# A change to a kernel

A Trainium2 kernel in raw Bass. Each change is traced through the code before it is run; then its result is given, and at the end why.

## The inputs

From the reference program:

~~~python
D_MODEL = 1024
BATCH = 1
SEQ = 512
DEPTH = 2
CHUNK = 64
N_EVEN = (DEPTH + 1) // 2
N_ODD = DEPTH // 2
GLA_HEADS = 4
GLA_DK = 64
GLA_DV = 128
GLA_GATE_RANK = 16
GLA_TAU = 16.0
SWA_Q_HEADS = 8
SWA_KV_HEADS = 2
SWA_HEAD_DIM = 64
SWA_WINDOW = 128
SWA_WINDOW_CHUNKS = SWA_WINDOW // CHUNK
ROPE_THETA = 10000.0
GDN_HEADS = 8
GDN_DK = 128
GDN_DV = 128
CONV_K = 4
CONV_CH = 2 * GDN_HEADS * GDN_DK + GDN_HEADS * GDN_DV
D_FF = ((8 * D_MODEL + 3 * 256 - 1) // (3 * 256)) * 256
ALPHA = (2 * DEPTH) ** 0.25
BETA_INIT = (8 * DEPTH) ** -0.25
LN_EPS = 1e-5
RMS_EPS = 1e-6
EVEN_WIDTHS = (GLA_HEADS * GLA_DK, GLA_HEADS * GLA_DK, GLA_HEADS * GLA_DV, GLA_GATE_RANK,
               GLA_HEADS * GLA_DV, SWA_Q_HEADS * SWA_HEAD_DIM, SWA_KV_HEADS * SWA_HEAD_DIM,
               SWA_KV_HEADS * SWA_HEAD_DIM)
EVEN_IN = sum(EVEN_WIDTHS)
EVEN_MIX = GLA_HEADS * GLA_DV + SWA_Q_HEADS * SWA_HEAD_DIM
ODD_WIDTHS = (CONV_CH, GDN_HEADS, GDN_HEADS, GDN_HEADS * GDN_DV)
def setup_inputs(seed: int = 0) -> dict:
    key = jax.random.key(seed)
    ks = jax.random.split(key, 24)
    f32 = jnp.float32
    nrm = lambda kk, shape, scale: jax.random.normal(kk, shape, f32) * scale
    dt0 = jnp.exp(jax.random.uniform(ks[10], (N_ODD, GDN_HEADS), f32, math.log(1e-3), math.log(1e-1)))
    return {
        'x': nrm(ks[0], (BATCH, SEQ, D_MODEL), 1.0),
        'ev_w_in': nrm(ks[1], (N_EVEN, D_MODEL, EVEN_IN), D_MODEL ** -0.5),
        'ev_gla_w_a2': nrm(ks[2], (N_EVEN, GLA_GATE_RANK, GLA_HEADS * GLA_DK), GLA_GATE_RANK ** -0.5),
        'ev_gla_b_a': nrm(ks[3], (N_EVEN, GLA_HEADS * GLA_DK), 0.1),
        'ev_gla_norm_g': 1.0 + nrm(ks[4], (N_EVEN, GLA_HEADS * GLA_DV), 0.02),
        'ev_swa_sinks': nrm(ks[5], (N_EVEN, SWA_Q_HEADS), 1.0),
        'ev_w_out': nrm(ks[6], (N_EVEN, EVEN_MIX, D_MODEL), BETA_INIT * EVEN_MIX ** -0.5),
        'od_w_in': nrm(ks[7], (N_ODD, D_MODEL, ODD_IN), D_MODEL ** -0.5),
        'od_conv_w': nrm(ks[8], (N_ODD, CONV_K, CONV_CH), CONV_K ** -0.5),
        'od_a_log': jnp.log(jax.random.uniform(ks[9], (N_ODD, GDN_HEADS), f32, 1.0, 16.0)),
        'od_dt_bias': dt0 + jnp.log(-jnp.expm1(-dt0)),
        'od_norm_g': 1.0 + nrm(ks[11], (N_ODD, GDN_DV), 0.02),
        'od_w_out': nrm(ks[12], (N_ODD, ODD_MIX, D_MODEL), BETA_INIT * ODD_MIX ** -0.5),
        'ffn_w_gate': nrm(ks[13], (DEPTH, D_MODEL, D_FF), D_MODEL ** -0.5),
        'ffn_w_up': nrm(ks[14], (DEPTH, D_MODEL, D_FF), D_MODEL ** -0.5),
        'ffn_w_down': nrm(ks[15], (DEPTH, D_FF, D_MODEL), BETA_INIT * D_FF ** -0.5),
        'ln1_g': 1.0 + nrm(ks[16], (DEPTH, D_MODEL), 0.02),
        'ln1_b': nrm(ks[17], (DEPTH, D_MODEL), 0.02),
        'ln2_g': 1.0 + nrm(ks[18], (DEPTH, D_MODEL), 0.02),
        'ln2_b': nrm(ks[19], (DEPTH, D_MODEL), 0.02),
    }
def setup_inputs(seed=0):
    import zlib
    import numpy as np
    out = dict(_drawn_inputs(seed))
    spreads = {}
    factors = {'ev_gla_w_a2': 3.332,
     'ev_gla_b_a': 8.0,
     'ev_gla_norm_g': 8.0,
     'ev_swa_sinks': 8.0,
     'od_norm_g': 67.017}
    for name, (base, spread) in spreads.items():
        noise = np.random.default_rng([zlib.crc32(name.encode()), seed]).standard_normal(out[name].shape)
        drawn = base * np.exp(spread * noise) if base else spread * noise
        out[name] = jnp.asarray(drawn.astype(out[name].dtype))
    for name, factor in factors.items():
        out[name] = (out[name] * factor).astype(out[name].dtype)
    return out
~~~

## The kernel

This version passes the check below. Parts that the changes do not touch are left out, as marked.

~~~python
from contextlib import ExitStack
import numpy as np
import concourse.bass as bass
from concourse import mybir
F32 = mybir.dt.float32
F32R = mybir.dt.float32r
I32 = mybir.dt.int32
ALU = mybir.AluOpType
ACT = mybir.ActivationFunctionType
AX = mybir.AxisListType.X
P = 128
D = 1024
SEQ = 512
NT = SEQ // P
KD = D // P
CH = 64
NC = SEQ // CH
# ... lines 18 to 22 left out
GH, GDK, GDV, GRANK, TAU = 4, 64, 128, 16, 16.0
# ... lines 24 to 30 left out
GK0 = GQ0 + GH * GDK
GV0 = GK0 + GH * GDK
GA0 = GV0 + GH * GDV
GR0 = GA0 + GRANK
SQ0 = GR0 + GH * GDV
SKV0 = SQ0 + QH * HD
OQ0, OK0, OV0 = 0, D, 2 * D
BA0 = CONV_CH
OG0 = BA0 + 2 * GDN_H
WCOLS = 2048
LEVELS = (32, 64)
# ... lines 42 to 49 stand in the diff
    eye32 = (i[:, None] % SB == j[None, :]).astype(np.float32)
    neg32 = np.where(j[None, :] < i[:, None] % SB, 0.0, NEG).astype(np.float32)
    own32 = (i[:, None] // SB == np.arange(P // SB)[None, :]).astype(np.float32)
    spans = []
    for lv in LEVELS:
        last = i // (2 * lv) * (2 * lv) + lv - 1
        lo, hi = np.minimum(i, last), np.maximum(i, last)
        spans.append(((i[:, None] > lo[None, :]) & (i[:, None] <= hi[None, :])).astype(np.float32))
    small = np.concatenate([own32, ones32, eye32, neg32] + spans, 1)
    inv = np.float32(10000.0) ** (-np.arange(RH, dtype=np.float32) / np.float32(RH))
    ang = np.arange(SEQ, dtype=np.float32)[:, None] * inv[None, :]
    rope = np.stack([np.cos(ang), np.sin(ang)], 1).astype(np.float32)
    rope = rope.reshape(NT, P, 2 * RH).transpose(1, 0, 2).reshape(P, -1)
    keep = np.broadcast_to((np.arange(SEQ) % CH != 0).astype(np.float32), (P, SEQ))
    return {
        "c_eye": np.eye(P, dtype=np.float32),
        "c_upto": upto,
        "c_odd": np.ascontiguousarray(np.concatenate([(neg_t == 0.0).astype(np.float32), neg_t], 1)),
        "c_rope": np.ascontiguousarray(rope),
        "c_keep": np.ascontiguousarray(keep),
        "c_small": np.ascontiguousarray(small),
    }
def weight_plan(A):
# ... lines 73 to 94 left out
    add_tm(("gv",), ev, KD, GV0, 512)
    add_tm(("gr",), ev, KD, GR0, 512)
    for half in range(2):
        add_tm(("mix", 0, half), A["ev_w_out"][0], KD, half * 512, 512)
    ffn(0)
    for part, c0 in ((1, OK0), (0, OQ0), (2, OV0)):
        for n in range(0, KD, 2):
            add(("conv", part * KD + n), od, 0, KD, c0 + n * P, 256)
    for half in range(2):
        add_tm(("og", half), od, KD, OG0 + half * 512, 512)
    for half in range(2):
        add_tm(("mix", 1, half), A["od_w_out"][0], KD, half * 512, 512)
# ... lines 107 to 109 left out
ROWS32_AT = 8
GRAM_FROM, QGRAM_FROM = 2, 11
BLOCKS_AT, ROWS_FROM = 12, 13
CONV_ORDER = [part * KD + n for part in (1, 0, 2) for n in range(KD)]
# ... lines 114 to 121 stand in the diff
    tiles = range(NT)
    def ln(i):
        u.extend(("xT", i, k) for k in range(KD))
    def ffn(layer):
# ... lines 126 to 128 left out
            u.extend(("down", layer, half, t) for t in tiles)
    u += [("sq", t) for t in tiles] + [("skv", t) for t in tiles] + [("const", 0), ("const", 1)]
    u += [("gq", 0), ("gq", 1), ("gk", 0), ("gk", 1), ("ga",)]
    for t in tiles:
# ... lines 133 to 143 stand in the diff
    ln(2)
    for i, n in enumerate(CONV_ORDER):
        u.append(("conv", n))
        if i == 1:
            u.append(("ba_fm",))
# ... lines 149 to 158 left out
    for t in tiles:
        def filler(place):
            return [FILLERS[t, place]] if (t, place) in FILLERS else []
        def both(*names):
            return [(name, t, hg) for name in names for hg in range(2)]
# ... lines 164 to 172 stand in the diff
        u += both("o", "u") if t else both("u", "o")
        u += both("kv") if t < NT - 1 else []
    u += TAIL_FILLERS[1] + [("oT", 1, NT - 1, 0), ("oT", 1, NT - 1, 1)]
    u += [("mix", 1, half, t) for half in range(2) for t in tiles if ("mix", 1, half, t) not in FILLED]
    ln(3)
    ffn(1)
# ... lines 179 to 185 stand in the diff
        elif key == FILLERS[0, -1]:
            ring, turn = [0, 1, 2, 3, 6, 7, 4, 5], 0
        if key in held:
            b = held[key]
# ... lines 190 to 195 left out
def trunk_kernel(nc, A, out):
# ... lines 197 to 203 left out
    with ctx:
        base = (nc.sbuf_base + 63) // 64 * 64
        here = [base]
        def sb(name, shape, dt=F32, at=None):
            size = (int(np.prod(shape[1:])) * 4 + 31) // 32 * 32
            off = here[0] if at is None else at
            if at is None:
                here[0] += size
            assert off + size <= nc.sbuf_usable_end, (name, off + size)
            return nc.alloc_sbuf_tensor_at(name, shape, dt, offset=off)
# ... lines 214 to 254 left out
        g_mu = sb("g_mu", [P, GH])
        g_var = sb("g_var", [P, GH])
        ARENA = here[0]
        q_pad = sb("q_pad", [P, GH, SEQ])
        g_q = sb("g_q", [P, 2, SEQ])
        g_k = sb("g_k", [P, 2, SEQ])
# ... lines 261 to 263 left out
        g_v = sb("g_v", [P, NT, GH * GDV])
        g_r_at = here[0]
        g_r = sb("g_r", [P, NT, GH * GDV])
        warm = sb("warm", [P, SEQ], F32R, at=g_r_at)
        g_ga = sb("g_ga", [P, SEQ])
        g_a2 = sb("g_a2", [P, GH * GDK])
# ... lines 270 to 278 stand in the diff
        s_v = sb("s_v", [P, NT, KVH * HD])
        s_vsh = sb("s_vsh", [P, NT, KVH * HD])
        s_qT = sb("s_qT", [P, QH // 2, SEQ])
        s_kT = sb("s_kT", [P, 2 * KVH, CH + SEQ])
# ... lines 283 to 297 left out
        qkv = sb("qkv", [P, 3 * KD, SEQ])
# ... lines 299 to 308 left out
        ba_fm = sb("ba_fm", [P, SEQ], at=here[0])
# ... lines 310 to 347 left out
        def bank(key):
            return banks[slot[key][0]]
        def full(e, key):
            if e is nc.vector or e is nc.scalar:
                e.drain()
            e.wait_ge(bank_full[slot[key][0]], slot[key][1] + 1)
        def taken(e, key):
            e.wait_ge(bank_taken[slot[key][0]], slot[key][1] + 1)
        def take(ins, key):
            ins.then_inc(bank_taken[slot[key][0]], 1)
# ... lines 358 to 370 left out
        def low_part_there(e, i, k):
            e.wait_ge(s[("x_lo_even", "x_lo_odd")[k % 2]], KD // 2 * i + k // 2 + 1)
# ... lines 373 to 412 left out
        tile_cols = [slice(t * P, (t + 1) * P) for t in range(NT)]
# ... lines 414 to 516 left out
        def _(pool):
# ... lines 518 to 522 left out
            def low_parts(i):
                for k in range(1, KD, 2):
                    pool.wait_ge(s["x_hi_ready"], KD * i + k + 1)
# ... lines 526 to 529 left out
            pool.memset(s_kT[:, :, 0:CH], 0.0).then_inc(zeroed, 1)
            pool.memset(q_pad[:, :, :], 0.0).then_inc(zeroed, 1)
            pool.memset(g_at[:, :, :], 0.0).then_inc(zeroed, 1)
# ... lines 533 to 619 left out
        def _(act):
            steps = [0]
            split = [0]
            def link(ins):
                steps[0] += 1
                ins.then_inc(s["act_step"], 1)
                act.wait_ge(s["act_step"], steps[0])
# ... lines 627 to 636 left out
            def round_x(i):
                for k in range(KD):
                    taken(act, ("xT", i, k))
                    act.activation(x_hi[:, k, :], f_ab[:, k % 4, :], ACT.Copy).then_inc(s["x_hi_ready"], 1)
# ... lines 641 to 648 left out
                    act.activation(x_hi[:, 4 * i:4 * i + 4, tile_cols[t]], fm4(("oT", layer, t, i)),
                                   ACT.Copy).then_inc(s["o_hi_ready"], 1)
# ... lines 651 to 672 left out
            def round_first(k):
                act.wait_ge(x_fm_landed[k], 16)
                act.activation(x_hi[:, k, :], x_fm[:, k, :], ACT.Copy).then_inc(s["x_hi_ready"], 1)
# ... lines 676 to 691 left out
            act.dma_start(s_vsh[CH:P, :, :], s_v[0:CH, :, :]).then_inc(s["sv_shifted"], 16)
            act.dma_start(s_vsh[0:CH, 1:NT, :], s_v[CH:P, 0:NT - 1, :]).then_inc(s["sv_shifted"], 16)
# ... lines 694 to 702 left out
            take(act.activation(g_ga[:, :], bank(("ga",))[:, :], ACT.Copy), ("ga",))
            split_to(first_block[("gv",)] + 1)
            for t in range(NT):
                full(act, ("qT", t))
                take(act.activation(s_qT[:, :, tile_cols[t]], fm4(("qT", t)), ACT.Copy), ("qT", t))
                full(act, ("kT", t))
                take(act.activation(s_kT[:, :, CH + t * P:CH + (t + 1) * P], fm4(("kT", t)), ACT.Copy), ("kT", t))
# ... lines 710 to 718 left out
            split_to(first_block[("gr",)])
            for t in range(NT):
                full(act, ("gv", t))
                take(act.activation(g_v[:, t, :], bank(("gv", t))[:, :], ACT.Copy), ("gv", t))
            split_to(first_block[("gr",)] + 1)
            for t in range(NT):
                full(act, ("kd", t))
                take(act.activation(g_kdt[:, :, :], bank(("kd", t))[:, 0:2 * P].rearrange("p (k n) -> p k n", k=2),
                                    ACT.Copy), ("kd", t))
                for g in range(KVH):
# ... lines 729 to 742 stand in the diff
                   .then_inc(s["o_rstd"], 1)
                if t:
                    round_o(0, t - 1)
            round_o(0, NT - 1)
            split_to(first_block[("mix", 0, 1)])
            full(act, ("mix", 0, 0, NT - 1))
# ... lines 749 to 753 left out
            split_to(first_block[("conv", KD)])
            layer_norm(2)
            split_to(first_block[("conv", KD)] + 1)
# ... lines 757 to 761 left out
            def silu_conv(i):
                n = CONV_ORDER[i]
                taken(act, ("conv", n))
                act.activation(qkv[:, n, :], conv_acc(i), ACT.Silu).then_inc(s["conv_silu"], 1)
            for i, n in enumerate(CONV_ORDER):
                split_to(first_block[("conv", n - n % 2)] + 1)
                full(act, ("conv", n))
                act.activation(conv_acc(i), bank(("conv", n))[:, :], ACT.Copy,
# ... lines 770 to 794 left out
                if i == BLOCKS_AT:
                    act.wait_ge(s["a32_out"], 16)
                    act.wait_ge(s["x_affine"], 4 * NT)
                    for q in range(P // SB):
                        rows = slice(q * SB, (q + 1) * SB)
# ... lines 800 to 815 left out
            def filler(t, place):
                name = FILLERS.get((t, place))
                if name is not None and name[0] == "og":
                    full(act, name)
                    take(act.activation(gate_s[:, name[2], name[1] * 512:(name[1] + 1) * 512], bank(name)[:, :],
                                        ACT.Silu), name)
# ... lines 822 to 876 left out
        def _(dve):
            steps = [0]
            def link(ins):
                steps[0] += 1
                ins.then_inc(s["dve_step"], 1)
                dve.wait_ge(s["dve_step"], steps[0])
            def k4(key):
                return bank(key)[:, :].rearrange("p (k n) -> p k n", k=4)
            def across(col, n):
                return col.unsqueeze(2).broadcast_to([col.shape[0], col.shape[1], n])
            def over_heads(mat, heads):
                return mat.unsqueeze(1).broadcast_to([mat.shape[0], heads, mat.shape[1]])
            def round_x(i):
                gcol = 32 * ((i + 1) % 2) + 8 * ((i - 1) // 2)
                def low(k):
                    dve.wait_ge(s["x_hi_ready"], KD * i + k + 1)
# ... lines 893 to 903 left out
            def round_o(layer, t):
                for i in range(2):
                    dve.wait_ge(s["o_hi_ready"], 2 * (NT * layer + t) + i + 1)
                    cols = x_hi[:, 4 * i:4 * i + 4, tile_cols[t]].bitcast(F32)
                    take(dve.tensor_tensor(x_lo[:, 4 * i:4 * i + 4, tile_cols[t]], k4(("oT", layer, t, i)), cols,
                                           ALU.subtract), ("oT", layer, t, i))
# ... lines 910 to 941 left out
            def add_sublayer(i, group, layer, half, t):
                key = (group, layer, half, t)
                if i > 1:
                    dve.wait_ge(s["x_affine"], 2 * NT * (i - 2) + 2 * (t + 1))
                else:
                    dve.wait_ge(s["x_landed"], 16)
                full(dve, key)
                cols = x_tm[:, t, half * 512:(half + 1) * 512]
                take(dve.scalar_tensor_tensor(cols, cols, ALPHA, bank(key)[:, :], ALU.mult, ALU.add), key)
                taken(dve, key)
                dve.bn_stats(stats[:, t, half, :], cols).then_inc(s["half_stats"], 1)
# ... lines 953 to 964 left out
            for k in range(KD):
# ... lines 966 to 970 left out
                dve.wait_ge(s["x_hi_ready"], k + 1)
# ... lines 972 to 1016 left out
            for n in range(2):
                bv = g_B[:, n, :].rearrange("p (c l) -> p c l", l=CH)
                ins = dve.tensor_tensor(s_p[:, n, :].rearrange("p (c l) -> p c l", l=CH),
                                        bv[:, :, CH - 1:CH].broadcast_to([P, NC, CH]), bv, ALU.subtract)
# ... lines 1021 to 1023 left out
            for e in range(2):
                rows = slice(e * GDK, (e + 1) * GDK)
                dve.tensor_tensor(q_pad[rows, e:GH:2, :], g_q[rows, :, :], g_e[rows, :, :], ALU.mult)\
# ... lines 1027 to 1029 left out
            dve.tensor_tensor(g_kd[:, :, :], g_k[:, :, :], s_p[:, :, :], ALU.mult).then_inc(s["k_decayed"], 1)
            dve.wait_ge(s["g_exp"], 3)
            dve.tensor_tensor(g_k[:, :, :], g_k[:, :, :], s_p[:, :, :], ALU.mult).then_inc(s["k_gated"], 1)
            def heads4(ap):
                return ap.rearrange("p (h n) -> p h n", h=4)
            for t in range(NT):
                for g in range(KVH):
                    key = ("score", t, g)
                    hs = slice(4 * g, 4 * g + 4)
                    full(dve, key)
                    if t == 0:
                        link(dve.memset(k4(key)[0:CH, :, 0:CH], NEG))
                    link(dve.tensor_reduce(s_max[:, hs], k4(key), AX, ALU.max))
                    link(dve.scalar_tensor_tensor(s_max[:, hs], s_max[:, hs], HD ** -0.5, sinks[:, hs],
                                                  ALU.mult, ALU.max))
                    take(dve.scalar_tensor_tensor(heads4(s_p[:, g, :]), k4(key), HD ** -0.5,
                                                  across(s_max[:, hs], P), ALU.mult, ALU.subtract), key)
# ... lines 1047 to 1054 stand in the diff
                    v = 2 * t + c
                    for h in range(GH):
                        rows = slice((h % 2) * GDK, (h % 2 + 1) * GDK)
                        col = (2 * t + c + 1) * CH - 1
                        ins = dve.scalar_tensor_tensor(
                            g_S[rows, (v + 1) % 2, h // 2, :], g_S[rows, v % 2, h // 2, :],
                            g_e[rows, h // 2, col:col + 1], bank(key)[rows, h * GDV:(h + 1) * GDV],
# ... lines 1062 to 1064 left out
                for g in range(KVH):
                    hs = slice(4 * g, 4 * g + 4)
# ... lines 1067 to 1070 left out
                key = ("gout", t)
                full(dve, key)
                og = heads4(o_tm[:, t % 2, 0:512])
                link(dve.tensor_reduce(g_mu[:, :], k4(key), AX, ALU.add))
                link(dve.tensor_scalar(g_mu[:, :], g_mu[:, :], 1.0 / GDV, None, ALU.mult))
                take(dve.tensor_tensor(og, k4(key), across(g_mu[:, :], GDV), ALU.subtract), key)
# ... lines 1077 to 1082 left out
                link(dve.tensor_tensor(og, og, across(g_var[:, :], GDV), ALU.mult))
                dve.wait_ge(s["gr_ready"], t + 1)
                dve.tensor_tensor(o_tm[:, t % 2, 0:512], o_tm[:, t % 2, 0:512], g_r[:, t, :], ALU.mult)\
                   .then_inc(s["o_even"], 1)
                key = ("sout", t)
                full(dve, key)
                take(dve.tensor_tensor(o_tm[:, t % 2, 512:D].rearrange("p (h n) -> p h n", h=QH),
                                       bank(key)[:, :].rearrange("p (h n) -> p h n", h=QH),
# ... lines 1091 to 1099 stand in the diff
            layer_norm(2, "down", 0)
            round_x(2)
            low_part_there(dve, 2, KD - 2)
            low_part_there(dve, 2, KD - 1)
# ... lines 1104 to 1106 left out
            def bank16(key):
                return bank(key)[:, :].rearrange("p (m c) -> p m c", c=SB)
            def square_sums(name, which):
                for j in range(2):
                    full(dve, (name, j))
                    tmp = GA[:, 0:4, :].rearrange("p a b -> p (a b)").rearrange("p (m c) -> p m c", c=SB)
                    link(dve.tensor_tensor(tmp, bank16((name, j)), over_heads(o_eye32[:, :], TH // 2), ALU.mult))
# ... lines 1114 to 1123 left out
            rows_in, at, spent = {i: [] for i in range(len(CONV_ORDER))}, ROWS_FROM, 0
# ... lines 1125 to 1132 left out
            for i, n in enumerate(CONV_ORDER):
# ... lines 1134 to 1146 left out
                    take(dve.tensor_copy(ba_fm[:, :], bank(("ba_fm",))[:, :]), ("ba_fm",))
# ... lines 1148 to 1162 left out
                if i == DECAY_AT:
                    full(dve, ("decay",))
                    dve.tensor_copy(dec_rows[:, :], bank(("decay",))[0:TH, 4 * TH:4 * TH + P]).then_inc(s["dec_rows_ready"], 1)
# ... lines 1166 to 1226 left out
            def filler(t, place):
                name = FILLERS.get((t, place))
                if name is not None and name[0] == "mix":
                    add_sublayer(3, *name)
            dve.wait_ge(s["x_affine"], 4 * NT)
            for t in range(NT):
                H = range(2)
# ... lines 1234 to 1264 left out
                for hg in H:
                    full(dve, ("qk", t, hg))
                    dve.wait_ge(s["gt_exp"], 2 * t + hg + 1)
                    take(dve.tensor_tensor(GT[:, hsl[hg], :], k4(("qk", t, hg)), GT[:, hsl[hg], :], ALU.mult),
                         ("qk", t, hg))
                filler(t, 1)
# ... lines 1271 to 1273 left out
                def state_part(hg):
                    key = ("kS", t, hg)
                    full(dve, key)
                    for h in range(4 * hg, 4 * hg + 4):
                        vt = qkv[:, 2 * KD + h, tile_cols[t]]
                        ins = dve.scalar_tensor_tensor(vt, k4(key)[:, h % 4, :], nbexp[:, t, h:h + 1], vt,
# ... lines 1280 to 1283 left out
                key = ("m1", t, 64)
# ... lines 1285 to 1288 left out
                    state_part(1)
                    round_o(1, t - 1)
                taken(dve, ("kTM", t, 1))
                for hg in H if t < NT - 1 else ():
# ... lines 1293 to 1299 stand in the diff
                    take(dve.tensor_tensor(OO[:, hsl[hg], :], k4(key), across(rq[:, t, hsl[hg]], P),
                                           ALU.mult), key)
                for hg in H if t < NT - 1 else ():
                    key = ("kv", t, hg)
                    full(dve, key)
                    if t == 0:
                        take(dve.tensor_copy(ST[:, hsl[hg], :], k4(key)), key)
                        continue
                    for h in range(4 * hg, 4 * hg + 4):
                        ins = dve.scalar_tensor_tensor(ST[:, h, :], ST[:, h, :], edl[:, h:h + 1],
                                                       k4(key)[:, h % 4, :], ALU.mult, ALU.add)
                    take(ins, key)
# ... lines 1312 to 1317 stand in the diff
            layer_norm(3, "mix", 1)
            round_x(3)
            ffn(1)
            layer_norm(4, "down", 1)
        @block_.tensor
        def _(pe):
            def fill(key):
                b, nth = slot[key]
                if nth:
                    pe.wait_ge(bank_taken[b], nth)
                return bank(key)
            def done(ins, key):
                ins.then_inc(bank_full[slot[key][0]], 1)
# ... lines 1331 to 1334 left out
            def weights_there(b, kk):
                nk, n = blocks[b][2], len(pieces(b))
                if kk % (nk // n) == 0:
                    low_weights(pe, b, kk // (nk // n))
            def weights(b, kk, c0, width):
                n = blocks[b][3]
                at_ = kk * n + c0
                return tuple(w[:, b % 2, at_:at_ + width] for w in (w_hi, w_lo))
            def xcols(k, cols):
                return x_hi[:, k, cols], x_lo[:, k, cols]
            def hcols(k, cols):
                return h_hi[:, k, cols], h_lo[:, k, cols]
# ... lines 1347 to 1359 stand in the diff
                        done(ins, keys[n])
            def few_columns(key, w):
                ps = fill(key)
                quarters = P // SB
                for j, x in enumerate((x_hi, x_lo)):
                    for k in range(KD):
                        q = k % quarters
                        ins = pe.matmul(ps[q * SB:(q + 1) * SB, :], w[:, k, :], x[:, k, :].bitcast(F32),
                                        start=j == 0 and k < quarters, stop=j == 1 and k >= KD - quarters,
                                        skip_group_check=True)
                done(ins, key)
            def tm_group(name, wait_k, src=xcols, kt=KD, in_turn=False, tiles=range(NT), pair_last=False):
                b = first_block[name]
                while b < NB and blocks[b][0] == name:
# ... lines 1374 to 1376 left out
                    steps = [(kk, t) for kk in range(nk) for t in tiles]
                    if in_turn and k0 + nk == kt:
                        steps = [(kk, t) for t in tiles for kk in range(nk)]
                    waited = -1
                    for kk, t in steps:
                        if kk > waited:
                            weights_there(b, kk)
# ... lines 1384 to 1408 left out
            def tile_of(key, k0=0, k1=KD):
                b = first_block[key[:-1]]
                if key[0] == "mix" and k0 == 0:
                    for i in range(2):
                        taken(pe, ("oT", key[1], key[-1], i))
                ps = fill(key) if k0 == 0 else bank(key)
                for k in range(k0, k1):
                    weights_there(b + k // 4, k % 4)
                    ins = mm3(ps[:, :], xcols(k, tile_cols[key[-1]]), weights(b + k // 4, k % 4, 0, 512),
                              k == 0, k == KD - 1)
                if k1 == KD:
                    done(ins, key)
            def filler(t, place, k0=0, k1=KD):
                if (t, place) in FILLERS:
                    tile_of(FILLERS[t, place], k0, k1)
# ... lines 1424 to 1431 left out
            def turn_o(layer, t):
                for i in range(2):
                    if layer == 0:
                        pe.wait_ge(s["o_even"], t + 1)
                        taken(pe, ("sout", t))
                    else:
                        pe.wait_ge(s["o_odd"], 2 * t + i + 1)
                    ps = fill(("oT", layer, t, i))
                    for j in range(4):
                        k = 4 * i + j
                        src = o_tm[:, t % 2, k * P:(k + 1) * P] if layer == 0 else OO[:, k, :]
                        ins = pe.transpose(ps[:, j * P:(j + 1) * P], src, eye[:, :])
                    done(ins, ("oT", layer, t, i))
# ... lines 1445 to 1448 left out
                    tiles = [t for t in range(NT) if ("mix", layer, half, t) not in FILLED]
                    tm_group(("mix", layer, half), have, in_turn=half == 1, tiles=tiles)
                turn_x(2 * layer + 1)
            def ffn(layer):
                for f in range(0, KF, 2):
                    fresh = 2 * layer + 1 if f == 0 else None
# ... lines 1455 to 1469 left out
            for i, (src, n) in enumerate(((vec_rows, 66), (conv_rows, 96))):
                ps = fill(("const", i))
                done(pe.transpose(ps[:, 0:n], src[0:n, :], eye[0:n, 0:n]), ("const", i))
# ... lines 1473 to 1475 left out
            for t in range(NT):
                ps = fill(("qT", t))
# ... lines 1478 to 1480 left out
                done(ins, ("qT", t))
                ps = fill(("kT", t))
# ... lines 1483 to 1485 left out
                done(ins, ("kT", t))
            taken(pe, ("ga",))
            for n in range(2):
                ps = fill(("a2", n))
                done(pe.matmul(ps[:, :], g_a2[:, n * P:(n + 1) * P], g_ga[:, :], start=True, stop=True), ("a2", n))
            tm_group(("gv",), no_wait)
            pe.wait_ge(s["k_gated"], 1)
            pe.wait_ge(s["k_decayed"], 1)
            pe.wait_ge(s["q_gated"], 2)
# ... lines 1495 to 1501 stand in the diff
                for h in range(GH):
                    pe.matmul(ps[rows, h * GDV:(h + 1) * GDV], q_pad[:, h, cols], g_S[:, c, h // 2, :],
                              start=h == 0, stop=False, skip_group_check=True)
            def chunk_state(t, c):
                rows = slice(c * CH, (c + 1) * CH)
                ps = fill(("gstate", t, c))
                for h in range(GH):
                    dims = slice(h % 2 * GDK, (h % 2 + 1) * GDK)
                    ins = pe.matmul(ps[dims, h * GDV:(h + 1) * GDV], g_kdt[rows, h // 2, dims],
                                    g_v[rows, t, h * GDV:(h + 1) * GDV], start=True, stop=True)
                done(ins, ("gstate", t, c))
            for t in range(NT):
                for g in range(KVH):
                    ps = fill(("score", t, g))
                    for hh in range(4):
                        h = 4 * g + hh
                        for c in range(2):
                            chunk = 2 * t + c
                            ins = pe.matmul(ps[c * CH:(c + 1) * CH, hh * P:(hh + 1) * P],
                                            s_qT[:, h // 2, chunk * CH:(chunk + 1) * CH],
                                            s_kT[:, 2 * g + h % 2, chunk * CH:chunk * CH + 2 * CH],
                                            start=True, stop=True)
                    done(ins, ("score", t, g))
                ps = fill(("kd", t))
# ... lines 1526 to 1538 stand in the diff
                    taken(pe, ("gstate", t - 1, 1))
                across_chunks(t, 0, go, True)
                chunk_state(t, 1)
                taken(pe, ("gstate", t, 0))
# ... lines 1543 to 1550 stand in the diff
                    ps = fill(("probT", t, g))
# ... lines 1552 to 1557 stand in the diff
                    for hh in range(4):
                        h = 4 * g + hh
                        for c in range(2):
                            vals = s_vsh if c == 0 else s_v
                            ins = pe.matmul(ps[c * CH:(c + 1) * CH, h * HD:(h + 1) * HD],
# ... lines 1563 to 1573 stand in the diff
            def own_products(name, n0, i0, h):
                pe.wait_ge(s["conv_silu"], i0 + h + 1)
                for t in range(NT):
                    ps = fill((name, t // 2)) if h == 0 and t % 2 == 0 else bank((name, t // 2))
                    col = (t % 2 * GDN_H + h) * SB
                    for q in range(P // SB):
                        own = qkv[:, n0 + h, t * P + q * SB:t * P + (q + 1) * SB]
                        ins = pe.matmul(ps[q * SB:(q + 1) * SB, col:col + SB], own, own, start=True, stop=True)
                    if t % 2 and h == KD - 1:
                        done(ins, (name, t // 2))
            fm_block(first_block[("conv", KD)], [("conv", KD), ("conv", KD + 1)], fresh=2)
            for i, n in enumerate(CONV_ORDER):
                b = first_block[("conv", n - n % 2)]
                if i >= 2:
                    ps = fill(("conv", n))
                    for k in range(KD):
                        if n % 2 == 0:
                            weights_there(b, k)
                        ins = mm3(ps[:, :], weights(b, k, (n % 2) * P, P), xcols(k, ALL), k == 0, k == KD - 1)
                    done(ins, ("conv", n))
                if i == 1:
                    pe.wait_ge(s["ba_landed"], 16)
                    few_columns(("ba_fm",), ba_w)
                if i == 2:
                    taken(pe, ("ba_fm",))
                    ps = fill(("ba",))
# ... lines 1600 to 1624 left out
            def per_head(key, fn):
                ps = fill(key)
                for q in range(4):
                    ins = fn(ps[:, q * P:(q + 1) * P], 4 * key[-1] + q)
                done(ins, key)
            def mul(o, a, b_):
                return pe.matmul(o, a, b_, start=True, stop=True)
            for t in range(NT):
                tc_ = tile_cols[t]
                H = range(2)
# ... lines 1635 to 1637 left out
                def grams():
                    for lv in LEVELS:
                        ps = fill(("gram", t, lv))
                        for h in range(GDN_H):
                            for q in range(1, P // lv, 2):
                                ins = mul(ps[q * lv:(q + 1) * lv, h * lv:(h + 1) * lv], own_cols(KD + h, q, lv),
                                          own_cols(KD + h, q - 1, lv))
                        done(ins, ("gram", t, lv))
                def small_product():
                    taken(pe, ("gram", t, 32))
                    pe.wait_ge(s["blocks_landed"], 64 * (t + 1))
                    ps = fill(("m1", t, 32))
                    for h in range(GDN_H):
                        for q in (0, 2):
                            rows = slice((q + 1) * SB, (q + 2) * SB)
                            ins = mul(ps[q * SB:(q + 1) * SB, h * SB:(h + 1) * SB], G_small[rows, h, :],
                                      blocks_in[rows, h, 1, :])
                    done(ins, ("m1", t, 32))
                def small_blocks():
                    taken(pe, ("m1", t, 32))
                    ps = fill(("ds", t, 32))
                    for h in range(GDN_H):
                        for q in (0, 2):
                            rows = slice(q * SB, (q + 1) * SB)
                            ins = mul(ps[rows, h * SB:(h + 1) * SB], blocks_in[rows, h, 0, :], M_small[rows, h, :])
                    done(ins, ("ds", t, 32))
                grams()
# ... lines 1665 to 1670 stand in the diff
                for hg in H:
# ... lines 1672 to 1682 stand in the diff
                    filler(t, 2, 0, 2)
                    small_blocks()
                    filler(t, 2, 2, 4)
                for hg in H if t else ():
                    taken(pe, ("kv", t - 1, hg))
                    per_head(("kS", t, hg), lambda o, h: mul(o, qkv[:, KD + h, tc_], ST[:, h, :]))
                taken(pe, ("ds", t, 32))
                taken(pe, ("gram", t, 64))
                ps = fill(("m1", t, 64))
                for h in range(GDN_H):
                    ins = mul(ps[0:HALF, h * HALF:(h + 1) * HALF], G_large[:, h, :], SS[HALF:P, h, HALF:P])
                done(ins, ("m1", t, 64))
                ps = fill(("tt", t))
                for h in range(GDN_H):
# ... lines 1697 to 1703 stand in the diff
                taken(pe, ("tt", t))
                ps = fill(("ds", t, 64))
                for h in range(GDN_H):
                    ins = mul(ps[0:HALF, h * HALF:(h + 1) * HALF], T_upper[:, h, :], M_large[:, h, :])
                done(ins, ("ds", t, 64))
                if t:
                    pe.wait_ge(s["q_decayed"], 2 * t)
                    for hg in H:
                        ps = fill(("o", t, hg))
                        for q in range(4):
                            pe.matmul(ps[:, q * P:(q + 1) * P], qkv[:, 4 * hg + q, tc_], ST[:, 4 * hg + q, :],
                                      start=q == 0, stop=False, skip_group_check=True)
                filler(t, 2, 6, 7)
                taken(pe, ("ds", t, 64))
                for hg in H:
                    taken(pe, ("vTM", t, hg))
                    if t:
# ... lines 1721 to 1727 stand in the diff
                    ps = bank(("o", t, hg)) if t else fill(("o", t, hg))
                    for q in range(4):
                        h = 4 * hg + q
                        ins = pe.matmul(ps[:, q * P:(q + 1) * P], GT[:, h, :], EE[:, h, :],
                                        start=t == 0 and q == 0, stop=q == 3, skip_group_check=True)
                    done(ins, ("o", t, hg))
# ... lines 1734 to 1739 stand in the diff
            mix_and_norm(1)
            ffn(1)
_INS = ["x", "ev_w_in", "ev_gla_w_a2", "ev_gla_b_a", "ev_gla_norm_g", "ev_swa_sinks", "ev_w_out", "od_w_in",
        "od_conv_w", "od_a_log", "od_dt_bias", "od_norm_g", "od_w_out", "ffn_w_gate", "ffn_w_up", "ffn_w_down",
        "ln1_g", "ln1_b", "ln2_g", "ln2_b"]
def kernel(**inputs):
# ... lines 1746 to 1749 left out
    given = {n: np.ascontiguousarray(inputs[n]) for n in _INS}
    given.update(shape_constants())
    given["x_fm"] = np.ascontiguousarray(given["x"][0].T)
# ... lines 1753 to 1759 left out
~~~

## The check

Each version is built for the chip and then run in the instruction-level simulator with its race detector on. The run must end, and the outputs must be finite and agree with the reference within bounds. A version can fail by a data race, a semaphore race, a deadlock, NaN or inf, wrong values, a read of memory that it has not written, or a refusal by the build. The simulator fills memory that was never written with NaN and refuses most reads of bytes that still belong to an earlier tile.

## Change 1, to the kernel above

~~~diff
--- before.py
+++ after.py
@@ -42,8 +42,7 @@
 SB = 32
 def shape_constants():
     i = np.arange(P)
-    same = (i[:, None] // CH) == (i[None, :] // CH)
-    upto = (same & (i[:, None] <= i[None, :])).astype(np.float32)
+    upto = (i[:, None] % CH <= np.arange(CH)[None, :]).astype(np.float32)
     neg_t = np.where(i[:, None] <= i[None, :], 0.0, NEG).astype(np.float32)
     j = np.arange(SB)
     ones32 = (i[:, None] // SB == i[None, :] // SB).astype(np.float32)
@@ -114,8 +113,10 @@
 FILLERS = {(0, -1): ("og", 0, 0), (0, 0): ("og", 0, 1), (0, 1): ("og", 0, 2), (0, 2): ("og", 0, 3),
            (1, 1): ("og", 1, 0), (1, 3): ("og", 1, 1), (2, 1): ("og", 1, 2), (2, 3): ("og", 1, 3),
            (3, 1): ("mix", 1, 0, 0), (3, 3): ("mix", 1, 0, 1)}
-TAIL_FILLERS = {0: [("mix", 0, 0, 0), ("mix", 0, 0, 1)], 1: [("mix", 1, 0, 2)]}
-FILLED = set(FILLERS.values()) | set(TAIL_FILLERS[0]) | set(TAIL_FILLERS[1])
+EVEN_FILLERS = [[("gr", 0), ("gr", 1)], [("gr", 2)], [("gr", 3)], [("mix", 0, 0, 0)]]
+TAIL_FILLERS = {0: [("mix", 0, 0, 1)], 1: [("mix", 1, 0, 2)]}
+LAST_FILLERS = {0: [("mix", 0, 0, 2)], 1: []}
+FILLED = set(FILLERS.values()) | set(EVEN_FILLERS[-1]) | set(TAIL_FILLERS[0] + TAIL_FILLERS[1] + LAST_FILLERS[0])
 OG_ORDER = [FILLERS[k] for k in sorted(FILLERS) if FILLERS[k][0] == "og"]
 def unit_plan():
     u = []
@@ -133,11 +134,12 @@
         u += [("qT", t), ("kT", t)]
     u += [("a2", 0), ("a2", 1)] + [("gv", t) for t in tiles]
     for t in tiles:
-        u += [("score", t, 0), ("score", t, 1), ("kd", t), ("gr", t), ("gattn", t), ("gstate", t, 0), ("gout", t),
-              ("gstate", t, 1), ("probT", t, 0), ("probT", t, 1), ("sout", t)]
+        u += [("score", t, 0), ("score", t, 1), ("kd", t)] + EVEN_FILLERS[t]
+        u += [("gattn", t), ("gstate", t, 0), ("gout", t), ("gstate", t, 1), ("probT", t, 0), ("probT", t, 1)]
         if t:
             u += [("oT", 0, t - 1, 0), ("oT", 0, t - 1, 1)]
-    u += TAIL_FILLERS[0] + [("oT", 0, NT - 1, 0), ("oT", 0, NT - 1, 1)]
+        u += [("sout", t)]
+    u += TAIL_FILLERS[0] + [("oT", 0, NT - 1, 0), ("oT", 0, NT - 1, 1)] + LAST_FILLERS[0]
     u += [("mix", 0, half, t) for half in range(2) for t in tiles if ("mix", 0, half, t) not in FILLED]
     ln(1)
     ffn(0)
@@ -164,9 +166,9 @@
         gram = [("gram", t, 32), ("gram", t, 64)]
         m1, ds = [("m1", t, 32)], [("ds", t, 32)]
         if t == 0:
-            u += filler(-1) + gram + both("kTM", "vTM") + filler(0) + both("qk") + filler(1) + m1 + filler(2) + ds
+            u += filler(-1) + gram + both("kTM") + filler(0) + both("vTM", "qk") + filler(1) + m1 + filler(2) + ds
         else:
-            u += gram + both("kTM", "vTM") + m1 + ds + both("qk") + filler(1) + both("kS")
+            u += gram + both("kTM", "vTM") + m1 + both("qk") + ds + filler(1) + both("kS")
         u += [("m1", t, 64), ("tt", t)] + filler(3)
         u += [("oT", 1, t - 1, 0), ("oT", 1, t - 1, 1)] if t else []
         u += [("ds", t, 64)]
@@ -179,7 +181,7 @@
     held = {(name, j): 6 + j for name in ("gr32", "qg32") for j in range(2)}
     uses, slots, turn, ring = [0] * 8, {}, 0, list(range(8))
     for key in u:
-        if key == ("conv", CONV_ORDER[0]):
+        if key == ("ba_fm",):
             ring, turn = list(range(6)), 0
         elif key == ("conv", CONV_ORDER[BLOCKS_AT]):
             ring, turn = list(range(4)), 0
@@ -270,9 +272,9 @@
         ga_w = sb("ga_w", [P, KD, SB])
         g_keep = sb("g_keep", [P, SEQ])
         g_norm = sb("g_norm", [P, GH * GDV])
-        g_at = sb("g_at", [P, GH, P])
+        g_at = sb("g_at", [P, GH, CH])
         g_kdt = sb("g_kdt", [P, 2, P])
-        upto = sb("upto", [P, P])
+        upto = sb("upto", [P, CH])
         g_S = sb("g_S", [P, 2, 2, GDV])
         rope = sb("rope", [P, NT, 2, RH])
         r_tmp = sb("r_tmp", [P, 4, QH, RH])
@@ -729,14 +731,16 @@
                     act.wait_ge(s["s_shift"], KVH * t + g + 1)
                     act.activation(s_snk[:, 4 * g:4 * g + 4], s_snk[:, 4 * g:4 * g + 4], ACT.Exp)
                     act.activation(s_p[:, g, :], s_p[:, g, :], ACT.Exp).then_inc(s["s_prob"], 1)
-                full(act, ("gr", t))
-                take(act.activation(g_r[:, t, :], bank(("gr", t))[:, :], ACT.Silu), ("gr", t))
-                if t == NT - 1:
+                for key in EVEN_FILLERS[t]:
+                    if key[0] == "gr":
+                        full(act, key)
+                        take(act.activation(g_r[:, key[1], :], bank(key)[:, :], ACT.Silu), key)
+                if t == NT - 2:
                     split_to(first_block[("mix", 0, 0)])
                 for g in range(KVH):
                     full(act, ("probT", t, g))
                     take(act.activation(s_pT[:, g, :], bank(("probT", t, g))[:, :], ACT.Copy), ("probT", t, g))
-                if t == NT - 1:
+                if t == NT - 2:
                     split_to(first_block[("mix", 0, 0)] + 1)
                 act.wait_ge(s["o_var"], t + 1)
                 act.activation(g_var[:, :], g_var[:, :], ACT.Sqrt, scale=1.0 / GDV, bias=eps[:, 0:1])\
@@ -1047,8 +1051,8 @@
                     dve.tensor_tensor(s_snk[:, hs], sinks[:, hs], s_max[:, hs], ALU.subtract)\
                        .then_inc(s["s_shift"], 1)
                 full(dve, ("gattn", t))
-                take(dve.copy_predicated(g_at[:, :, :], over_heads(upto[:, :].bitcast(I32), GH), k4(("gattn", t))),
-                     ("gattn", t))
+                take(dve.copy_predicated(g_at[:, :, :], over_heads(upto[:, :].bitcast(I32), GH),
+                                         bank(("gattn", t))[:, 0:GH * CH].rearrange("p (h n) -> p h n", h=GH)), ("gattn", t))
                 for c in range(2):
                     key = ("gstate", t, c)
                     full(dve, key)
@@ -1091,9 +1095,11 @@
                                        across(s_den[:, :], HD), ALU.mult), key)
                 if t:
                     round_o(0, t - 1)
-            for key in TAIL_FILLERS[0]:
+            for key in EVEN_FILLERS[-1] + TAIL_FILLERS[0]:
                 add_sublayer(1, *key)
             round_o(0, NT - 1)
+            for key in LAST_FILLERS[0]:
+                add_sublayer(1, *key)
             layer_norm(1, "mix", 0)
             round_x(1)
             ffn(0)
@@ -1293,7 +1299,6 @@
                     hs = hsl[hg]
                     dve.tensor_tensor(KH[:, hs, :], KH[:, hs, :], across(to_end[:, t, hs], P), ALU.mult)\
                        .then_inc(s["kd_ready"], 1)
-                filler(t, 3)
                 for hg in H:
                     key = ("o", t, hg)
                     full(dve, key)
@@ -1312,6 +1317,7 @@
             out_square_sum(NT - 1)
             for hg in range(2):
                 out_scale(NT - 1, hg)
+            filler(NT - 1, 3)
             for key in TAIL_FILLERS[1]:
                 add_sublayer(3, *key)
             round_o(1, NT - 1)
@@ -1347,13 +1353,25 @@
             ALL = slice(0, SEQ)
             def fm_block(b, keys, fresh=None, width=P):
                 steps = [(n, k) for n in range(len(keys)) for k in range(KD)]
+                for k in range(KD) if fresh is not None else ():
+                    weights_there(b, k)
+                    pe.wait_ge(s["x_hi_ready"], KD * fresh + k + 1)
+                    x = xcols(k, ALL)
+                    for n in range(len(keys)):
+                        ps = fill(keys[n]) if k == 0 else bank(keys[n])
+                        w = weights(b, k, n * P, P)
+                        pe.matmul(ps[:, :], w[0], x[0], start=k == 0, stop=False)
+                        pe.matmul(ps[:, :], w[1], x[0], start=False, stop=False)
+                    low_part_there(pe, fresh, k)
+                    for n in range(len(keys)):
+                        ins = pe.matmul(bank(keys[n])[:, :], weights(b, k, n * P, P)[0], x[1], start=False, stop=k == KD - 1)
+                        if k == KD - 1:
+                            done(ins, keys[n])
                 if fresh is not None:
-                    steps = [(n, k) for k in range(KD) for n in range(len(keys))]
+                    return
                 for n, k in steps:
                     if n == 0:
                         weights_there(b, k)
-                    if fresh is not None and n == 0:
-                        low_part_there(pe, fresh, k)
                     ps = fill(keys[n]) if k == 0 else bank(keys[n])
                     ins = mm3(ps[:, :], weights(b, k, n * P, P), xcols(k, ALL), k == 0, k == KD - 1)
                     if k == KD - 1:
@@ -1495,7 +1513,6 @@
             pe.wait_ge(s["sv_shifted"], 32)
             taken(pe, ("kT", NT - 1))
             taken(pe, ("qT", NT - 1))
-            taken(pe, ("gv", NT - 1))
             def across_chunks(t, c, ps, start):
                 rows = slice(c * CH, (c + 1) * CH)
                 cols = slice(t * P + c * CH, t * P + (c + 1) * CH)
@@ -1526,13 +1543,18 @@
                 for n in range(2):
                     ins = pe.transpose(ps[:, n * P:(n + 1) * P], g_kd[:, n, tile_cols[t]], eye[:, :])
                 done(ins, ("kd", t))
-                tile_of(("gr", t))
+                for key in EVEN_FILLERS[t]:
+                    tile_of(key)
                 ps = fill(("gattn", t))
                 for h in range(GH):
-                    ins = pe.matmul(ps[:, h * P:(h + 1) * P], g_k[:, h // 2, tile_cols[t]],
-                                    q_pad[:, h, tile_cols[t]], start=True, stop=True)
+                    for c in range(2):
+                        cols = slice(t * P + c * CH, t * P + (c + 1) * CH)
+                        ins = pe.matmul(ps[c * CH:(c + 1) * CH, h * CH:(h + 1) * CH], g_k[:, h // 2, cols],
+                                        q_pad[:, h, cols], start=True, stop=True)
                 done(ins, ("gattn", t))
                 taken(pe, ("kd", t))
+                if t == 0:
+                    taken(pe, ("gv", NT - 1))
                 chunk_state(t, 0)
                 go = fill(("gout", t))
                 if t:
@@ -1543,8 +1565,10 @@
                 across_chunks(t, 1, go, True)
                 taken(pe, ("gattn", t))
                 for h in range(GH):
-                    ins = pe.matmul(go[:, h * GDV:(h + 1) * GDV], g_at[:, h, :], g_v[:, t, h * GDV:(h + 1) * GDV],
-                                    start=False, stop=h == GH - 1, skip_group_check=True)
+                    for c in range(2):
+                        rows = slice(c * CH, (c + 1) * CH)
+                        ins = pe.matmul(go[rows, h * GDV:(h + 1) * GDV], g_at[rows, h, :], g_v[rows, t, h * GDV:(h + 1) * GDV],
+                                        start=False, stop=h == GH - 1, skip_group_check=True)
                 done(ins, ("gout", t))
                 for g in range(KVH):
                     pe.wait_ge(s["s_prob"], KVH * t + g + 1)
@@ -1552,6 +1576,8 @@
                     for j in range(4):
                         ins = pe.transpose(ps[:, j * P:(j + 1) * P], s_p[:, g, j * P:(j + 1) * P], eye[:, :])
                     done(ins, ("probT", t, g))
+                if t:
+                    turn_o(0, t - 1)
                 ps = fill(("sout", t))
                 for g in range(KVH):
                     taken(pe, ("probT", t, g))
@@ -1563,11 +1589,11 @@
                                             s_pT[:, g, hh * P + c * CH:hh * P + (c + 1) * CH],
                                             vals[:, t, g * HD:(g + 1) * HD], start=True, stop=True)
                 done(ins, ("sout", t))
-                if t:
-                    turn_o(0, t - 1)
             for key in TAIL_FILLERS[0]:
                 tile_of(key)
             turn_o(0, NT - 1)
+            for key in LAST_FILLERS[0]:
+                tile_of(key)
             mix_and_norm(0)
             ffn(0)
             turn_x(2)
@@ -1665,6 +1691,7 @@
                 for hg in H:
                     per_head(("kTM", t, hg), lambda o, h: pe.transpose(o, qkv[:, KD + h, tc_], eye[:, :]))
                 filler(t, -1, 4, 8)
+                filler(t, 0)
                 if t == 0:
                     pe.wait_ge(s["conv_silu"], len(CONV_ORDER))
                     pe.wait_ge(s["t_blk_ready"], 1)
@@ -1672,11 +1699,10 @@
                     per_head(("vTM", t, hg), lambda o, h: pe.transpose(o, qkv[:, 2 * KD + h, tc_], eye[:, :]))
                 if t:
                     small_product()
-                filler(t, 0)
+                for hg in H:
+                    per_head(("qk", t, hg), lambda o, h: mul(o, qkv[:, KD + h, tc_], qkv[:, h, tc_]))
                 if t:
                     small_blocks()
-                for hg in H:
-                    per_head(("qk", t, hg), lambda o, h: mul(o, qkv[:, KD + h, tc_], qkv[:, h, tc_]))
                 filler(t, 1)
                 if t == 0:
                     small_product()
@@ -1697,7 +1723,8 @@
                     ins = pe.transpose(ps[0:HALF, h * HALF:(h + 1) * HALF], SS[0:HALF, h, 0:HALF], eye[0:HALF, 0:HALF])
                 done(ins, ("tt", t))
                 filler(t, 2, 4, 6)
-                filler(t, 3, 0, 6)
+                held = (0, 6, 8) if t < NT - 1 else (0, 3, 5)
+                filler(t, 3, *held[0:2])
                 if t:
                     turn_o(1, t - 1)
                 taken(pe, ("m1", t, 64))
@@ -1721,7 +1748,7 @@
                         taken(pe, ("kS", t, hg))
                     per_head(("u", t, hg), lambda o, h: mul(o, SS[:, h, :], qkv[:, 2 * KD + h, tc_]))
                 filler(t, 2, 7, 8)
-                filler(t, 3, 6, 8)
+                filler(t, 3, *held[1:3])
                 for hg in H:
                     taken(pe, ("u", t, hg))
                     taken(pe, ("qk", t, hg))
@@ -1734,6 +1761,7 @@
                 for hg in H if t < NT - 1 else ():
                     pe.wait_ge(s["kd_ready"], 2 * t + hg + 1)
                     per_head(("kv", t, hg), lambda o, h: mul(o, KH[:, h, :], EE[:, h, :]))
+            filler(NT - 1, 3, 5, 8)
             for key in TAIL_FILLERS[1]:
                 tile_of(key)
             turn_o(1, NT - 1)
~~~

### Trace

1. The hunks in order.
 - `upto` becomes [128, 64] (`c_upto`).
 - Filler lists: `EVEN_FILLERS` is new, ("mix",0,0,0) goes into t=3 of the even loop, and `LAST_FILLERS` holds ("mix",0,0,2).
 - Unit plan, even part: `gr` units regrouped, `oT` of t-1 placed before `sout` of t.
 - Unit plan, odd part: `vTM`, `qk` and `ds` reordered.
 - Bank ring: the switch to six banks moves to ("ba_fm",).
 - SBUF: `g_at` becomes [128,4,64], `upto` [128,64].
 - ACT: `gr` taken through the list, mix splits moved to t=2.
 - DVE: predicated copy on 256 columns, `add_sublayer` calls after the loop, filler(t,3) moved to the tail.
 - PE: `fm_block` fresh path, `gv` wait moved, fillers, 64-wide `gattn`, `gout` by chunk, `turn_o` before `sout`, odd-layer order, split of filler (3,3).

2. Mask and scores. Does the 64-wide form still give the same product? `i[:, None] % CH <= np.arange(CH)` keeps key i ≤ query j within a chunk. PE writes `ps[c * CH:(c + 1) * CH, h * CH:(h + 1) * CH]` from 64 columns of `g_k` and 64 of `q_pad`, so columns 0 to 255 on all 128 partitions are written. DVE reads exactly `[:, 0:GH * CH]`. Masked-out entries of `g_at` stay zero from the pool's `memset(g_at[:, :, :], 0.0)`. Cross-chunk entries were masked before and are not formed now. This closes.

3. `gout`. `across_chunks(t, c, go, True)` clears bits with `start=h == 0` on the 64 rows of its chunk, then each g_at matmul adds to `go[rows, ...]` with `start=False`. Operands sit on partitions `rows` and the output on the same `rows`, so the row tile for c=0 writes quadrants 0 and 1, and that for c=1 quadrants 2 and 3. The Trainium skill's PSUM page places the error in one bank × quadrant; the two chunks do not share one. Bits are set by `across_chunks`, so the add is an add. This closes.

4. `g_v`. `taken(pe, ("gv", NT - 1))` now comes at t=0 just before `chunk_state(t, 0)`, the first reader of `g_v`. Nothing between its old and new place reads `g_v`. Closed.

5. Overwriting of `x_hi`. `gr` reads x columns; ACT `round_o(0, t-1)` overwrites columns of tile t-1. gr0 and gr1 are issued at t=0, gr2 at t=1, gr3 at t=2; oT(0,0) comes at t=1, oT(0,1) at t=2, oT(0,2) at t=3. Each oT is later on PE than the gr that reads that tile, and the Trainium skill's TensorE page says matmuls complete in program order. Closed.

6. Weights for mix(0,0). ACT splits at t=2 after `full(act, ("gr", 3))`, since `EVEN_FILLERS[2]` is [gr3]. The w slots of the gr blocks are then free, and the mix tile at t=3 comes later. The insides of `split_to` are left out; the order shown holds.

7. Banks in the even loop. `ring` starts as `list(range(8))`, and the first change of ring shown is at `("ba_fm",)`, far later. The step that advances `turn` is left out; the names `ring, turn` and the resets `turn = 0` indicate one bank per unit, in rotation. With that, unit n waits through `fill` for unit n-8: `pe.wait_ge(bank_taken[b], nth)`.

8. t=0 by position: score0 0, score1 1, kd 2, gr0 3, gr1 4, gattn 5, gstate0 6, gout 7, gstate1 8, probT0 9, probT1 10, sout 11. gstate1 needs score0 taken (DVE, earlier); sout needs gr0 (ACT, before probT). Then t=1 starts at 12: score0 needs gr1, gr2 (15) needs gout(0), which DVE takes before `sout`. No cycle.

9. t=1 and t=2, positions within the iteration (13 units): score0 0, score1 1, kd 2, gr 3, gattn 4, gstate0 5, gout 6, gstate1 7, probT0 8, probT1 9, oT0 10, oT1 11, sout 12. Here oT1 reuses the bank of `gr` at 3. ACT takes `gr` before it takes either probT, without needing sout. So oT1 proceeds. Closed for t=1 and t=2.

10. t=3. `EVEN_FILLERS[3]` is [("mix",0,0,0)], so position 3 is that mix unit; `gattn` 4, gstate0 5, gout 6, gstate1 7, probT0 8, probT1 9, oT(0,2,0) 10, oT(0,2,1) 11, sout(3) 12. oT(0,2,1) is eight units after mix(0,0,0) and gets its bank. Who takes the mix unit, and when?

11. The ACT loop at t=3 acts only on `if key[0] == "gr"`, so ACT does not take it. Its one taker is DVE's `add_sublayer`, whose `take(dve.scalar_tensor_tensor(cols, cols, ALPHA, bank(key)...), key)` runs in `for key in EVEN_FILLERS[-1] + TAIL_FILLERS[0]:`. That loop stands after the `for t` loop, beside `round_o(0, NT - 1)`.

12. DVE at t=3 before that point: scores, gattn, both gstates, gout, then `full(dve, ("sout", 3))`, then `round_o(0, 2)`. So DVE must see sout(3) full before it reaches mix(0,0,0).

13. PE at t=3: kd, `tile_of(("mix",0,0,0))`, gattn, gstate0, gout, gstate1, probT0, probT1, then `turn_o(0, 2)`, then `ps = fill(("sout", t))`. In `turn_o`, i=0 fills the bank of kd, which ACT has taken. i=1 calls `fill(("oT", 0, 2, 1))` and waits until the mix unit is counted in `bank_taken` of that bank.

14. The circle: PE at oT(0,2,1) waits for DVE to take mix(0,0,0); DVE waits at `full(dve, ("sout", 3))`; sout(3) is issued by PE after that same `turn_o`. Can another increment of that `bank_taken` lift the count? Each use is counted once by its own taker, and `nth` counts all earlier uses of the bank, the mix included. No other unit holds that bank between them. ACT meanwhile reaches `round_o(0, 2)` and waits on oT(0,2,1), and can release nothing.

15. Was this present before? Earlier, position 3 at t=3 was gr3, taken by ACT; the mix units came after sout(3), and sout came before oT. Two moves combine: a unit taken only after the loop now stands inside it, and two oT units now stand between it and sout. The mix unit's own inputs are fine: `taken(pe, ("oT", 0, 0, i))` is met, since DVE did `round_o(0, 0)` at t=1. So PE does get as far as step 13.

16. Remaining places, briefly. In the tail, mix(0,0,1) is before oT(0,3) and mix(0,0,2) after it, and DVE takes them in that order. The fresh path of `fm_block` issues the hi·hi and lo·hi products, then waits `low_part_there` for the x_lo product; start at k=0 and stop at k=7 are in place, and the two keys occupy separate banks. The filler (3,3) is cut 0-3, 3-5, 5-8, covering all eight k, with DVE's `filler(NT - 1, 3)` moved after the outputs. For t=1 and t=2, place 3 is `og`, which DVE's filler ignores. All this lies after the stop in step 14.

17. Weighing. The circle in steps 10 to 14 does not depend on timing, only on program order and the eight-bank rotation; the advance of `turn` is not printed. It is met in the even layer, before the odd-layer changes. No earlier fault was found. The forecast is that PE, DVE and ACT stop at t=3 of the even loop, waiting on each other for ever.

Verdict before the run: it deadlocks (chance of passing: 6 in 100).

### Result

The version deadlocked.

~~~text
DeadlockException: Deadlock detected!
simulate(): machine quiescent with 29 timeline(s) still parked — deadlock:
  core 0 I-1293: parked on SemWait { wait: SyncWait { sync_type: semaphore, id: 106, ant_name: Some("bank_full6"), wait_mode: sem_ge_imm, wait_value: Some(10), wait_reg: None }, receive_overhead_ns: 8 }
  core 0 I-206: parked on SemWait { wait: SyncWait { sync_type: semaphore, id: 143, ant_name: Some("w_lo_ready"), wait_mode: sem_ge_imm, wait_value: Some(22), wait_reg: None }, receive_overhead_ns: 0 }
  core 0 I-2874: parked on SemWait { wait: SyncWait { sync_type: semaphore, id: 107, ant_name: Some("bank_full7"), wait_mode: sem_ge_imm, wait_value: Some(10), wait_reg: None }, receive_overhead_ns: 7 }
  core 0 I-510: parked on SemWait { wait: SyncWait { sync_type: semaphore, id: 142, ant_name: Some("w_hi_ready"), wait_mode: sem_ge_imm, wait_value: Some(21), wait_reg: None }, receive_overhead_ns: 35 }
[cut]
~~~

## Trying a fix

Step 14 found it. Counting 29 units before the even loop, ("oT", 0, 2, 1) is bank 6's tenth use, `bank_full6` >= 10, and ("sout", 3) is bank 7's, `bank_full7` >= 10. ("mix", 0, 0, 0) is bank 6's ninth; DVE must take it before ("sout", 3).

~~~diff
--- before.py
+++ after.py
@@ -1089,4 +1089,7 @@
                 dve.tensor_tensor(o_tm[:, t % 2, 0:512], o_tm[:, t % 2, 0:512], g_r[:, t, :], ALU.mult)\
                    .then_inc(s["o_even"], 1)
+                if t == NT - 1:
+                    for key in EVEN_FILLERS[-1]:
+                        add_sublayer(1, *key)
                 key = ("sout", t)
                 full(dve, key)
@@ -1096,5 +1099,5 @@
                 if t:
                     round_o(0, t - 1)
-            for key in EVEN_FILLERS[-1] + TAIL_FILLERS[0]:
+            for key in TAIL_FILLERS[0]:
                 add_sublayer(1, *key)
             round_o(0, NT - 1)
~~~

The mix tile is issued before `gattn` of t=3, and its split weights and ("oT", 0, 0, i) come from earlier work, so DVE can take it without ("sout", 3). That frees bank 6 for `turn_o`. The order of `half_stats` stays the same, as mix(0,0,0) is still added first. The risks are an earlier touch of `x_tm` and `stats`, whose placement is not printed, and an odd-layer fault that the stop hid. Both look small. Chance of passing: 86 in 100.

The patched version passed the check.

The run confirms that the deadlock is gone and that no second fault hid behind it in the simulator; the patched version was not run on a chip. The patch cures the fault and keeps every part of the change. It gives up the freedom to add this mix tile after the loop: DVE now adds it ahead of the `sout` scaling. Issuing `sout` before `turn_o` again would not be enough in place of the patch. DVE would pass `full(dve, ("sout", t))` at t=3 but then stop in `round_o(0, 2)`, which waits through ACT for the two `oT` units. One of these still refills the bank of the mix unit: the second if the unit plan is kept, the first if the plan is put back too.

## Why change 1 failed

The rule comes from the code: `fill` reuses a bank only after its previous unit is taken, so that taking may not stand behind a wait, direct or through another engine, on the unit that the `fill` is for or on one that PE issues after it. Before the change, ACT took that position's `gr` unit inside the loop. These are ordinary semaphore waits, so a chip would hang too (not run); the Trainium skill's page on debugging hangs names unsatisfiable semaphore waits as a cause.

The trace in hindsight. The forecast reached the real cause; steps 10 to 14 decided it, and they hold. Step 15 is wrong that two moves had to combine. The mix unit inside the loop with its taking after the loop is enough, because `round_o(0, t - 1)` at t=3 also stands before that taking and needs the `oT` unit that refills the bank. The new place of `sout` only makes DVE stop earlier, at `full(dve, ("sout", t))`.

Step 7 rested on the left-out advance of `turn`. The message's two bank waits agree with plain rotation over eight banks at these units, and the passing run with the mix taken inside the loop supports the same reading. Step 6 leaned on `split_to`, whose body is left out; the patched version keeps that order.

The trace named no second fault, and the run showed none. The places that step 16 closed remain in the patched version.

To carry over. When a unit moves into a loop that shares a rotating ring of banks, find the engine that takes it and check that the taking stands, in that engine's program, before any wait, direct or through another engine, on the unit that next fills the bank or on one issued after it. Reordering units can change which unit refills a bank, so recount the distance to the ring's length.
